# A change to a kernel

A Trainium2 kernel in raw Bass. Each change is traced through the code before it is run; then its result is given, and at the end why.

## The inputs

From the reference program:

~~~python
D_MODEL = 1024
BATCH = 1
SEQ = 512
DEPTH = 2
N_A = DEPTH // 2
N_B = DEPTH - N_A
CONV_WIDTH = 3
N_HEADS = 8
HEAD_DIM = 64
V_DIM = 2 * HEAD_DIM
D_FF = 4 * D_MODEL
Q_BLOCK = 128
EPS = 1e-6
NEG_INF = -1e30
kernel_name = "yoco_shortconv_diffattn_trunk"
_drawn_inputs = setup_inputs
def setup_inputs(seed: int = 0) -> dict:
    key = jax.random.key(seed)
    ks = jax.random.split(key, 24)
    f32 = jnp.float32
    def nrm(k, shape, scale):
        return jax.random.normal(k, shape, f32) * scale
    def gain(k, shape):
        return 1.0 + 0.02 * jax.random.normal(k, shape, f32)
    D = D_MODEL
    return {
        "x": jax.random.normal(ks[0], (BATCH, SEQ, D), f32),
        "a_norm": gain(ks[1], (N_A, D)),
        "a_w_in": nrm(ks[2], (N_A, D, 3 * D), D ** -0.5),
        "a_conv": nrm(ks[3], (N_A, CONV_WIDTH, D), CONV_WIDTH ** -0.5),
        "a_w_out": nrm(ks[4], (N_A, D, D), D ** -0.5),
        "kv_norm": gain(ks[5], (D,)),
        "w_kv": nrm(ks[6], (D, N_HEADS * 2 * HEAD_DIM + N_HEADS * V_DIM), D ** -0.5),
        "k_norm": gain(ks[7], (HEAD_DIM,)),
        "b_norm": gain(ks[8], (N_B, D)),
        "w_q": nrm(ks[9], (N_B, D, N_HEADS * 2 * HEAD_DIM), D ** -0.5),
        "q_norm": gain(ks[10], (N_B, HEAD_DIM)),
        "lam_q1": nrm(ks[11], (N_B, HEAD_DIM), 0.1),
        "lam_k1": nrm(ks[12], (N_B, HEAD_DIM), 0.1),
        "lam_q2": nrm(ks[13], (N_B, HEAD_DIM), 0.1),
        "lam_k2": nrm(ks[14], (N_B, HEAD_DIM), 0.1),
        "sub_norm": gain(ks[15], (N_B, V_DIM)),
        "w_o": nrm(ks[16], (N_B, N_HEADS * V_DIM, D), (N_HEADS * V_DIM) ** -0.5),
        "mlp_norm": gain(ks[17], (DEPTH, D)),
        "w_up": nrm(ks[18], (DEPTH, D, D_FF), D ** -0.5),
        "w_down": nrm(ks[19], (DEPTH, D_FF, D), D_FF ** -0.5),
    }
def setup_inputs(seed=0):
    import zlib
    import numpy as np
    out = dict(_drawn_inputs(seed))
    spreads = {}
    factors = {'kv_norm': 6.849,
     'k_norm': 8.0,
     'b_norm': 8.0,
     'q_norm': 8.0,
     'lam_k1': 3.357,
     'lam_q2': 3.85,
     'lam_k2': 5.641,
     'sub_norm': 8.0,
     'mlp_norm': 2.83}
    for name, (base, spread) in spreads.items():
        noise = np.random.default_rng([zlib.crc32(name.encode()), seed]).standard_normal(out[name].shape)
        drawn = base * np.exp(spread * noise) if base else spread * noise
        out[name] = __import__('jax').numpy.asarray(drawn.astype(out[name].dtype))
    for name, factor in factors.items():
        out[name] = (out[name] * factor).astype(out[name].dtype)
    return out
~~~

## The kernel

This version passes the check below. Parts that the changes do not touch are left out, as marked.

~~~python
import math
from contextlib import ExitStack
import concourse.bass as bass
from concourse import mybir
F32 = mybir.dt.float32
F32R = mybir.dt.float32r
BF16 = mybir.dt.bfloat16
ALU = mybir.AluOpType
ACT = mybir.ActivationFunctionType
AX_X = mybir.AxisListType.X
P = 128
T = 512
TB = T // P
D = 1024
KC = D // P
F = 4 * D
NQ = 4
H = 8
HD = 64
EPS = 1e-6
# ... lines 21 to 26 stand in the diff
ACC = 4
# ... lines 28 to 33 stand in the diff
S_MLP0 = S_OUT + N_OUT
S_V = S_MLP0 + NQ * 16
S_K = S_V + 8
S_Q = S_K + 8
# ... lines 38 to 44 stand in the diff
    return (n % 2) if S_Q <= n < S_WO else n % RING
def freed(n):
    if n >= S_WO and n < S_WO + 2:
# ... lines 48 to 51 left out
def at_start(i):
    return isinstance(i, int) and i == 0
# ... lines 54 to 61 left out
def build(nc, x, a_norm, a_w_in, a_conv, a_w_out, kv_norm, w_kv, k_norm, b_norm, w_q, q_norm,
          lam_q1, lam_k1, lam_q2, lam_k2, sub_norm, w_o, mlp_norm, w_up, w_down, out):
    with ExitStack() as ctx:
        def sb(name, shape, dt=F32):
            return ctx.enter_context(nc.sbuf_tensor(name, shape, dt))
        def sem(name):
            return ctx.enter_context(nc.semaphore(name))
        xT = sb("xT", [P, KC, T])
# ... lines 70 to 72 left out
        kv = sb("kv", [P, 16, T])
# ... lines 74 to 85 left out
        gains = sb("gains", [P, 5, KC])
        conv = sb("conv", [P, 3, KC])
        hg = sb("hg", [P, 3])
        hgs = sb("hgs", [P, 3])
        lamv = sb("lamv", [P, 4, HD])
        lamp = sb("lamp", [P, HD])
        lams = sb("lams", [P, 8])
        nms = sb("nms", [P, 4, TB])
        rcol = sb("rcol", [P, 4, TB])
# ... lines 95 to 103 stand in the diff
        g_a, g_m0, g_m1, g_kv, g_b = range(5)
        mix = [work[:, i * T:(i + 1) * T] for i in range(7)]
# ... lines 106 to 110 left out
        q_hi, q_lo = [ah[:, 6 + 2 * b, :] for b in range(2)], [ah[:, 7 + 2 * b, :] for b in range(2)]
        k_hi, k_lo = [ah[:, 10 + 2 * b, :] for b in range(2)], [ah[:, 11 + 2 * b, :] for b in range(2)]
        v_hi, v_lo = ah[:, 14, :].rearrange("p (t e) -> p t e", t=TB), ah[:, 15, :].rearrange("p (t e) -> p t e", t=TB)
        v_all = kv[:, 8:16, :].rearrange("p a b -> p (a b)").rearrange("p (t f) -> p t f", t=TB)
        x_tok = kv[:, 0:8, :].rearrange("p a b -> p (a b)").rearrange("p (t f) -> p t f", t=TB)
        raw_qk = [work[:, 0:T], work[:, 2 * T:3 * T]]
        sq_qk = [work[:, T:2 * T], work[:, 3 * T:4 * T]]
# ... lines 118 to 123 stand in the diff
        s_wlo = sem("s_wlo")
        s_used = sem("s_used")
        s_acc = sem("s_acc")
        s_zero = sem("s_zero")
        s_cst = sem("s_cst")
# ... lines 129 to 140 left out
        s_mix = sem("s_mix")
        s_r = sem("s_r")
# ... lines 143 to 155 stand in the diff
        s_vlo = sem("s_vlo")
        s_S = sem("s_S")
        s_mx = sem("s_mx")
        s_exp = sem("s_exp")
# ... lines 160 to 170 left out
        s_on = sem("s_on")
# ... lines 172 to 185 left out
        def _(sp):
            def load(n, src, off=0):
                if n >= RAW:
# ... lines 189 to 201 stand in the diff
                with sp.Fori(0, NQ) as q:
                    for j in range(8):
                        load(base + j, up_d[layer][:, :, bass.ds(q * D + j * P, P)], q * 16)
# ... lines 205 to 223 left out
        def _(pool):
# ... lines 225 to 233 left out
            def norm(i):
# ... lines 235 to 238 left out
                for m in range(KC):
                    pool.wait_ge(s_sq, 8 * i + m + 1)
                    nc.gpsimd.tensor_tensor(sqsum, sqsum, sqb[m % 2], ALU.add).then_inc(s_add, 1)
                    pool.wait_ge(s_add, 8 * i + m + 1)
                pool.wait_ge(s_nms, i + 1)
                nc.gpsimd.tensor_tensor(rcol[:, i, :], nms[:, i, :], mhalf[:, 0:TB], ALU.pow).then_inc(s_nrc, 1)
# ... lines 245 to 258 stand in the diff
            pool.wait_ge(s_alo, 32)
# ... lines 260 to 274 stand in the diff
            def out_lo(h):
                pool.wait_ge(s_hi, h + (8 * I_O + 1))
                nc.gpsimd.tensor_tensor(h2[:, 1, bass.ds(h, 1), :].rearrange("p a b -> p (a b)"), o_sb,
# ... lines 278 to 297 stand in the diff
            norm(NORM_M1)
        @block.tensor
        def _(pe):
            def wait_slab(n, off=0):
                pe.wait_ge(s_wlo, off + n + 1)
            def wait_acc(u, off=0):
                if u >= ACC:
                    pe.wait_ge(s_acc, off + u - ACC + 1)
            def product(bank, n, src, ks, wait_chunk=None, ks0=0, total=KC):
                s = slot(n)
                for k in ks:
                    if wait_chunk is not None:
                        wait_chunk(k)
                    for i, (w, half) in enumerate(((w_hi, 0), (w_hi, 1), (w_lo, 0))):
                        last = nc.tensor.matmul(ps[:, bank, :], w[:, s, k * P:(k + 1) * P], src(half, k),
                                                start=(k == 0 and i == 0), stop=(k == total - 1 and i == 2))
                return last
            def operand(i):
                return lambda half, k: h_of[i][:, half, k, :]
            def chunks_of(i):
                return lambda k: pe.wait_ge(s_lo, 8 * i + k + 1)
            def dense(n, u, i, first=False):
                wait_acc(u)
                wait_slab(n)
                product(u % ACC, n, operand(i), range(KC), chunks_of(i) if first else None).then_inc(s_used, 1)
# ... lines 323 to 328 left out
            def spread(bank, col, done, times=P):
                for t in range(TB):
                    last = nc.tensor.matmul(ps[:, bank, t * P:(t + 1) * P], col(t), ident[:], start=True, stop=True)
                last.then_inc(done, 1)
# ... lines 333 to 337 left out
            for t in range(TB):
                pe.wait_ge(s_x[t], 16)
                for hf in range(2):
                    for k in range(4):
                        c = (4 * hf + k) * P
                        last = nc.tensor.transpose(ps[:, 2 * t + hf, k * P:(k + 1) * P], x_tok[:, t, c:c + P], ident[:])
                    last.then_inc(s_xt, 1)
            pe.wait_ge(s_xd, TB)
# ... lines 346 to 354 stand in the diff
            def mlp(layer, base, ubase, inp, norm):
                def quarter(q, first=False, last=False):
                    for j in range(8):
                        wait_acc(ubase + j, q * 16)
# ... lines 359 to 407 left out
            def head_sums(i, sq, bank, at):
                pe.wait_ge(s_qsq, i + 1)
                if not at_start(i):
                    pe.wait_ge(s_qms, i * 2)
                for t in range(TB):
# ... lines 413 to 442 stand in the diff
                for c in range(2):
                    rows = slice(c * HD, (c + 1) * HD)
                    bank = 2 * (i % 2) + c
# ... lines 446 to 477 left out
            def out_spread(h):
                pe.wait_ge(s_ors, h + 1)
                spread(B_BC, lambda t: ors[:, 2 * t:2 * t + 1].to_broadcast([P, P]), s_obc)
# ... lines 481 to 548 stand in the diff
                    act.wait_ge(s_used, off + freed(n))
                nc.scalar.activation(w_hi[:, slot(n), :], w_raw[:, n % RAW, :], ACT.Copy).then_inc(s_whi, 1)
            def chunk_hi(i, m, g):
                nc.scalar.activation(h_of[i][:, 0, m, :], xT[:, m, :], ACT.Copy, scale=gains[:, g, m:m + 1]).then_inc(s_hi, 1)
# ... lines 553 to 556 left out
            def row_scales(count):
                act.wait_ge(s_nbc, count)
                nc.scalar.activation(rB[:], ps[:, BC, :], ACT.Copy).then_inc(s_rB, 1)
            for t in range(TB):
# ... lines 561 to 577 stand in the diff
                    row_scales(1)
                if n % 3 == 2:
                    j = n // 3
                    act.wait_ge(s_mix, 9 * (j + 1))
                    nc.scalar.activation(h2[:, 0, j, :], mix[5 + j % 2], ACT.Copy).then_inc(s_hi, 1)
# ... lines 583 to 596 stand in the diff
                            act.wait_ge(s_r, q * 8 + (32 * layer + jj + 1))
                            nc.scalar.activation(ah[:, jj, :], mix[jj % 2], ACT.Square).then_inc(s_ahi, 1)
# ... lines 599 to 608 left out
            def after0(m):
                act.wait_ge(s_acc, U_MLP0 + 56 + m + 1)
                chunk_hi(I_KV, m, g_kv)
                square(NORM_B, m)
            mlp(0, S_MLP0, U_MLP0, 2, after0)
# ... lines 614 to 653 stand in the diff
                    act.wait_ge(s_pv, h * 2 + i // 2 - 1)
                nc.scalar.activation(at_hi[i // 2][:, 0:i + 1, (i % 2) * P:(i % 2 + 1) * P],
                                     ps[:, B_AT, 0:(i + 1) * P].rearrange("p (j q) -> p j q", j=i + 1), ACT.Copy).then_inc(s_Thi, 1)
            def v_split(h):
                if not at_start(h):
                    act.wait_ge(s_pv, h * 2)
                nc.scalar.activation(v_hi, v_all[:, :, bass.ds(h * P, P)], ACT.Copy).then_inc(s_vhi, 1)
# ... lines 661 to 668 stand in the diff
                    act.wait_ge(s_ost, h)
                nc.scalar.activation(o_sb, ps[:, B_O, :], ACT.Copy).then_inc(s_oc, 1)
                nc.scalar.activation(o_sq, ps[:, B_O, :], ACT.Square).then_inc(s_oc, 1)
# ... lines 672 to 674 left out
            def next_slab(h, b):
                n = S_Q + HEAD_AHEAD + 1 + b
                off = h - b
                act.wait_ge(s_raw[n % RAW], off * 8 + 16 * (n // RAW + 1))
# ... lines 679 to 708 stand in the diff
            for m in range(KC):
                split(S_WO + m + AHEAD)
                act.wait_ge(s_acc, U_WO + m + 1)
                chunk_hi(I_M1, m, g_m1)
                square(NORM_M1, m)
            def after1(m):
# ... lines 715 to 722 left out
        def _(dve):
# ... lines 724 to 729 left out
            def split(n, off=0):
                dve.wait_ge(s_whi, off + n + 1)
                V.tensor_tensor(w_lo[:, slot(n), :], w_raw[:, n % RAW, :], w_hi[:, slot(n), :].bitcast(F32),
                                ALU.subtract).then_inc(s_wlo, 1)
            def chunk_lo(i, m, g):
                dve.wait_ge(s_hi, 8 * i + m + 1)
                V.scalar_tensor_tensor(h_of[i][:, 1, m, :], xT[:, m, :], gains[:, g, m:m + 1],
                                       h_of[i][:, 0, m, :].bitcast(F32), ALU.mult, ALU.subtract).then_inc(s_lo, 1)
            def residual(n, u, m, off=0):
                dve.wait_ge(s_used, off + n + 1)
                V.tensor_tensor(xT[:, m, :], ps[:, u % ACC, :], xT[:, m, :], ALU.add).then_inc(s_acc, 1)
            def mean_squares(i):
                dve.wait_ge(s_nst, i + 1)
                V.tensor_scalar(nms[:, i, :], ps[:, STAT, 0:2 * TB].rearrange("p (t c) -> p t c", c=2)[:, :, 0], 1.0 / D, EPS,
                                ALU.mult, ALU.add).then_inc(s_nms, 1)
            V.memset(ones2[:], 1.0).then_inc(s_cst, 1)
            V.memset(comp2[:], 0.0).then_inc(s_cst, 1)
            dve.wait_ge(s_cst, 2)
# ... lines 748 to 752 left out
            V.tensor_copy(identb[:], ident[:]).then_inc(s_cst, 1)
            for t in range(TB):
# ... lines 755 to 784 stand in the diff
                if n % 3 == 0:
                    V.tensor_tensor(cr, acc, rB[:], ALU.mult).then_inc(s_acc, 1)
                    dve.wait_ge(s_acc, n + 1)
# ... lines 788 to 794 left out
                else:
# ... lines 796 to 800 left out
                    V.tensor_tensor(z, br, t0, ALU.mult).then_inc(s_mix, 9 * (j + 1) - mixed[0])
                    mixed[0] = 9 * (j + 1)
                    dve.wait_ge(s_mix, mixed[0])
                    dve.wait_ge(s_hi, 8 * I_Z + j + 1)
                    V.tensor_tensor(h2[:, 1, j, :], z, h2[:, 0, j, :].bitcast(F32), ALU.subtract).then_inc(s_lo, 1)
            for m in range(KC):
# ... lines 807 to 812 stand in the diff
                    c = 32 * layer + j + 1
                    dve.wait_ge(s_used, q * 16 + base + j + 1)
                    if not (at_start(q) and layer == 0 and j < 2):
# ... lines 816 to 822 left out
                def quarter(q, first=False, last=False):
# ... lines 824 to 831 left out
                    for m in range(8):
                        n = base + 8 + m
                        if not (last and n + AHEAD + q * 16 >= S_END):
                            split(n + AHEAD, q * 16)
                        residual(n, ubase + 8 + m, m, q * 16)
                        if last:
                            after(m)
                quarter(0, first=True)
                with dve.Fori(1, NQ - 1) as q:
                    quarter(q)
                quarter(NQ - 1, last=True)
            def after0(m):
# ... lines 844 to 854 stand in the diff
                    dve.wait_ge(s_used, S_V + n + 1)
                    for t in range(TB):
                        V.tensor_scalar(v_all[:, t, g * T:(g + 1) * T], ps[:, (U_V + t) % ACC, :], rcol[:, NORM_B, t:t + 1], None,
# ... lines 858 to 860 left out
            def head_ms(i, b, bank, at):
                dve.wait_ge(s_qst, i + 1)
                if not (isinstance(i, int) and i < 2):
                    dve.wait_ge(s_qrs, i * 2 - 3)
                V.tensor_tensor(qms[:, b, :].rearrange("p (t c) -> p t c", c=2),
                                ps[:, bank, at:at + 8].rearrange("p (t c) -> p t c", c=2),
                                r2[:].unsqueeze(2).to_broadcast([P, TB, 2]), ALU.mult).then_inc(s_qms, 1)
                dve.wait_ge(s_qms, i * 2 + 1)
# ... lines 869 to 901 stand in the diff
                p1, p2 = p_buf[b][:, 0, 0:kw], p_buf[b][:, 1, 0:kw]
                dve.wait_ge(s_exp, h * 8 + 2 * i + 2)
                V.reciprocal(rinv[:, b, :], rsum[:, b, :]).then_inc(s_sc, 1)
# ... lines 905 to 908 left out
            def weights_lo(h, i):
                dve.wait_ge(s_Thi, h * 4 + i + 1)
                cols = slice((i % 2) * P, (i % 2 + 1) * P)
# ... lines 912 to 921 left out
            def next_slab(h, b):
                n = S_Q + HEAD_AHEAD + 1 + b
                dve.wait_ge(s_whi, h + (n - b + 1))
                V.tensor_tensor(w_lo[:, n % 2, :], w_raw[:, n % RAW, :], w_hi[:, n % 2, :].bitcast(F32),
# ... lines 926 to 961 stand in the diff
_INS = ["x", "a_norm", "a_w_in", "a_conv", "a_w_out", "kv_norm", "w_kv", "k_norm", "b_norm", "w_q", "q_norm",
        "lam_q1", "lam_k1", "lam_q2", "lam_k2", "sub_norm", "w_o", "mlp_norm", "w_up", "w_down"]
# ... lines 964 to 977 left out
~~~

## The check

Each version is built for the chip and then run in the instruction-level simulator with its race detector on. The run must end, and the outputs must be finite and agree with the reference within bounds. A version can fail by a data race, a semaphore race, a deadlock, NaN or inf, wrong values, a read of memory that it has not written, or a refusal by the build. The simulator fills memory that was never written with NaN and refuses most reads of bytes that still belong to an earlier tile.

## Change 1, to the kernel above

~~~diff
--- before.py
+++ after.py
@@ -21,6 +21,7 @@
 NEG = -1e30
 LAM_INIT = 0.8 - 0.6 * math.exp(-0.3 * 1)
 SLAB = 1024
+N_PAR = 12
 RAW = 2
 RING = 4
 AHEAD = 2
@@ -28,6 +29,8 @@
 BC, STAT = 6, 7
 B_Q, B_AT, B_O, B_BC = 4, 5, 6, 7
 HEAD_AHEAD = 2
+Q_BANK = (B_AT, B_Q)
+WO_BANK = (B_Q, 1, 2, 3, 0, 1, 2, 3)
 N_IN, N_OUT = 24, 8
 S_IN = 0
 S_OUT = S_IN + N_IN
@@ -38,7 +41,7 @@
 S_WO = S_Q + H
 S_MLP1 = S_WO + 8
 S_END = S_MLP1 + NQ * 16
-U_IN, U_OUT, U_MLP0, U_V, U_K, U_WO, U_MLP1 = 0, 24, 32, 96, 104, 114, 122
+U_IN, U_OUT, U_MLP0, U_V, U_K, U_WO, U_MLP1 = 0, 24, 32, 96, 104, 112, 120
 I_A, I_Z, I_M0, I_KV, I_Q, I_O, I_M1 = range(7)
 NORM_A, NORM_M0, NORM_B, NORM_M1 = range(4)
 def slot(n):
@@ -95,9 +98,11 @@
         r2 = sb("r2", [P, TB])
         qms = sb("qms", [P, 2, 8])
         qpw = sb("qpw", [P, 8])
+        q_scale = sb("q_scale", [P, 2, 2 * TB])
         oms = sb("oms", [P, 8])
         ors = sb("ors", [P, 8])
         nmax = sb("nmax", [P, 2, 2])
+        bias = sb("bias", [P, 2, 2])
         rsum = sb("rsum", [P, 2, 2])
         rinv = sb("rinv", [P, 2, 2])
         ps = ctx.enter_context(nc.psum_tensor("ps", [P, 8, T], F32))
@@ -118,6 +123,8 @@
         o_sb, o_sq = work[:, 2 * T:3 * T], work[:, 3 * T:4 * T]
         h_of = [h1, h2, h1, h2, h1, h2, h1]
         s_x = [sem(f"s_x{t}") for t in range(TB)]
+        s_gain_a = sem("s_gain_a")
+        s_conv = sem("s_conv")
         s_par = sem("s_par")
         s_raw = [sem(f"s_raw{i}") for i in range(RAW)]
         s_whi = sem("s_whi")
@@ -143,13 +150,14 @@
         s_ahi = sem("s_ahi")
         s_alo = sem("s_alo")
         s_lam = sem("s_lam")
-        s_qc = sem("s_qc")
         s_qsq = sem("s_qsq")
         s_qst = sem("s_qst")
         s_qms = sem("s_qms")
         s_qrs = sem("s_qrs")
         s_qbc = sem("s_qbc")
         s_qn = sem("s_qn")
+        s_khi = sem("s_khi")
+        s_klo = sem("s_klo")
         s_qhi = sem("s_qhi")
         s_qlo = sem("s_qlo")
         s_vhi = sem("s_vhi")
@@ -189,13 +197,29 @@
                     sp.wait_ge(s_wlo, off + n - RAW + 1)
                 dst = w_raw[:, n % RAW, :].rearrange("p (k c) -> p k c", k=src.shape[1])
                 sp.dma_start(dst, src).then_inc(s_raw[n % RAW], 16)
+            def small(dst, src):
+                sp.dma_start(dst, src).then_inc(s_par, 16)
+            def cols(w, c):
+                return w[:, :, c * P:(c + 1) * P]
             for t in range(TB):
                 sp.dma_start(x_tok[:, t, :], x_d[:, t, :]).then_inc(s_x[t], 16)
-            def cols(w, c):
-                return w[:, :, c * P:(c + 1) * P]
             for j in range(KC):
                 for i, part in enumerate((1, 2, 0)):
                     load(S_IN + 3 * j + i, cols(win_d, part * KC + j))
+                if j == 2:
+                    with nc.allow_non_contiguous_dma(reason="gains: one float a feature"):
+                        small(gains[:, g_m0:g_m1 + 1, :], mlp_norm.rearrange("l (k p) -> p l k", p=P))
+                        small(gains[:, g_kv, :], kv_norm.rearrange("(k p) -> p k", p=P))
+                        small(gains[:, g_b, :], b_norm.rearrange("l (k p) -> p (l k)", p=P))
+                if j == 4:
+                    with nc.allow_non_contiguous_dma(reason="gains: one float a feature"):
+                        for c in range(2):
+                            small(hg[c * HD:(c + 1) * HD, 0:1], q_norm.rearrange("l d -> d l"))
+                            small(hg[c * HD:(c + 1) * HD, 1:2], k_norm.rearrange("(d o) -> d o", o=1))
+                        small(hg[:, 2:3], sub_norm.rearrange("l d -> d l"))
+                if j == 6:
+                    for i, v in enumerate((lam_q1, lam_k1, lam_q2, lam_k2)):
+                        small(lamv[:, i, :], v.to_broadcast([P, HD]))
             for m in range(KC):
                 load(S_OUT + m, cols(wout_d, m))
             def mlp(layer, base):
@@ -245,14 +269,20 @@
             norm(NORM_A)
             norm(NORM_M0)
             norm(NORM_B)
-            def head_scale(i, b, sq):
+            def inverse_rms(i, b):
                 pool.wait_ge(s_qms, i * 2 + 2)
                 nc.gpsimd.tensor_tensor(qpw[:], qms[:, b, :], mhalf[:], ALU.pow).then_inc(s_qrs, 1)
                 pool.wait_ge(s_qrs, i * 2 + 1)
+            def k_scale(i, b, sq):
+                inverse_rms(i, b)
                 nc.gpsimd.tensor_tensor(sq.rearrange("p (t c d) -> p t c d", t=TB, c=2),
                                         qpw[:].rearrange("p (t c) -> p t c", c=2).unsqueeze(3).to_broadcast([P, TB, 2, HD]),
                                         rcol[:, NORM_B, :].unsqueeze(2).unsqueeze(3).to_broadcast([P, TB, 2, HD]),
                                         ALU.mult).then_inc(s_qrs, 1)
+            def make_q_scale(h, b):
+                inverse_rms(h + H, b)
+                nc.gpsimd.tensor_tensor(q_scale[:, b, :].rearrange("p (t c) -> p t c", c=2), qpw[:].rearrange("p (t c) -> p t c", c=2),
+                                        rcol[:, NORM_B, :].unsqueeze(2).to_broadcast([P, TB, 2]), ALU.mult).then_inc(s_qrs, 1)
             def out_scale(h):
                 pool.wait_ge(s_oms, h + 1)
                 nc.gpsimd.tensor_tensor(ors[:], oms[:], mhalf[:], ALU.pow).then_inc(s_ors, 1)
@@ -260,15 +290,16 @@
             pool.wait_ge(s_used, S_V)
             for t, b, j in zero:
                 nc.gpsimd.memset(t[b][:, j, 0:P].bitcast(F32), 0.0).then_inc(s_zero, 1)
-            for i in range(H + 2):
-                head_scale(i, i % 2, sq_qk[i % 2])
             def k_lo_part(h, b):
-                pool.wait_ge(s_qhi, h * 2 + 1)
+                pool.wait_ge(s_khi, h + 1)
                 nc.gpsimd.tensor_tensor(k_lo[b], kv[:, bass.ds(h, 1), :].rearrange("p a b -> p (a b)"), k_hi[b].bitcast(F32),
-                                        ALU.subtract).then_inc(s_qlo, 1)
-            def q_lo_part(h, b, raw):
-                pool.wait_ge(s_qhi, h * 2 + 2)
-                nc.gpsimd.tensor_tensor(q_lo[b], raw, q_hi[b].bitcast(F32), ALU.subtract).then_inc(s_qlo, 1)
+                                        ALU.subtract).then_inc(s_klo, 1)
+            for i in range(H):
+                k_scale(i, i % 2, sq_qk[i % 2])
+            for h in range(2):
+                k_lo_part(h, h)
+            for h in range(2):
+                make_q_scale(h, h)
             def v_split(h):
                 pool.wait_ge(s_vhi, h + 1)
                 nc.gpsimd.tensor_tensor(v_lo, v_all[:, :, bass.ds(h * P, P)], v_hi.bitcast(F32), ALU.subtract).then_inc(s_vlo, 1)
@@ -278,20 +309,13 @@
                                         h2[:, 0, bass.ds(h, 1), :].rearrange("p a b -> p (a b)").bitcast(F32),
                                         ALU.subtract).then_inc(s_lo, 1)
             def head(h, b, prev, nxt, far):
-                new_q = prev is not None and nxt is not None
-                if new_q:
+                if prev is not None and nxt is not None:
                     k_lo_part(nxt, 1 - b)
-                    q_lo_part(nxt, 1 - b, raw_qk[0])
+                    make_q_scale(nxt, 1 - b)
                 v_split(h)
                 if prev is not None:
                     out_scale(prev)
-                if far is not None:
-                    head_scale(far + H, b, sq_qk[0])
-                if prev is not None:
                     out_lo(prev)
-            for h in range(2):
-                k_lo_part(h, h)
-                q_lo_part(h, h, raw_qk[h])
             heads(pool, head)
             out_scale(H - 1)
             out_lo(H - 1)
@@ -346,9 +370,9 @@
             pe.wait_ge(s_xa, TB)
             for n in range(N_IN):
                 dense(S_IN + n, U_IN + n, I_A, n == 0)
-                if n == 0:
+                if n == 1:
                     norm_sums(NORM_A)
-                if n == 1:
+                if n == 2:
                     norm_spread(NORM_A)
             for m in range(KC):
                 dense(S_OUT + m, U_OUT + m, I_Z, m == 0)
@@ -413,30 +437,30 @@
                     last = nc.tensor.matmul(ps[:, bank, at + 2 * t:at + 2 * t + 2], sq[:, t * P:(t + 1) * P], comp2[:],
                                             start=True, stop=True)
                 last.then_inc(s_qst, 1)
-            def head_spread(i, sq, bank):
-                if not isinstance(i, int) or i > H + 2:
-                    pe.wait_ge(s_on, i - (H + 2))
+            def k_spread(i):
                 pe.wait_ge(s_qrs, i * 2 + 2)
-                if not at_start(i):
+                if i > 0:
                     pe.wait_ge(s_qn, i)
-                spread(bank, lambda t: sq[:, t * P:(t + 1) * P], s_qbc)
+                spread(BC, lambda t: sq_qk[i % 2][:, t * P:(t + 1) * P], s_qbc)
             for i in range(H + 2):
-                wait_acc(U_K + i)
+                if i < H:
+                    wait_acc(U_K + i)
+                bank = (U_K + i) % ACC if i < H else Q_BANK[i - H]
+                if i == H:
+                    pe.wait_ge(s_acc, U_K)
                 wait_slab(S_K + i)
                 inp = I_KV if i < H else I_Q
-                product((U_K + i) % ACC, S_K + i, operand(inp), range(0, 4), chunks_of(I_Q) if i == H else None)
+                product(bank, S_K + i, operand(inp), range(0, 3), chunks_of(I_Q) if i == H else None)
                 if i >= 1:
                     head_sums(i - 1, sq_qk[(i - 1) % 2], STAT, 0)
-                product((U_K + i) % ACC, S_K + i, operand(inp), range(4, KC), chunks_of(I_Q) if i == H else None).then_inc(s_used, 1)
-                if i >= 1:
-                    head_spread(i - 1, sq_qk[(i - 1) % 2], BC)
-            head_sums(H + 1, sq_qk[1], STAT, 0)
-            head_spread(H + 1, sq_qk[1], BC)
-            pe.wait_ge(s_qn, H + 2)
+                product(bank, S_K + i, operand(inp), range(3, KC), chunks_of(I_Q) if i == H else None).then_inc(s_used, 1)
+                if 1 <= i <= H:
+                    k_spread(i - 1)
             pe.wait_ge(s_acc, U_WO)
             def scores(h, i, b):
                 if i == 0:
-                    pe.wait_ge(s_qlo, h * 2 + 2)
+                    pe.wait_ge(s_klo, h + 1)
+                    pe.wait_ge(s_qlo, h + 1)
                 if not (at_start(h) and i < 2):
                     pe.wait_ge(s_exp, h * 8 + 2 * (i - 1))
                 kw = max((i + 1) * P, 2 * P)
@@ -481,68 +505,85 @@
             def project(h, b, ks):
                 if 0 in ks:
                     pe.wait_ge(s_wlo, h + (S_Q + 1))
-                    if not (isinstance(h, int) and h == HEAD_AHEAD):
-                        pe.wait_ge(s_qms, h * 2 + 2 * H)
+                    pe.wait_ge(s_qlo, h)
+                    pe.wait_ge(s_qsq, h + H)
                 return product(B_Q, S_Q + b, operand(I_Q), ks)
+            def project_out(m, bank, ks):
+                if 0 in ks:
+                    wait_slab(S_WO + m)
+                return product(bank, S_WO + m, operand(I_O), ks, chunks_of(I_O))
             def head(h, b, prev, nxt, far):
                 scores(h, 2, b)
                 if far is not None:
                     project(far, b, range(0, 3))
+                elif nxt is not None:
+                    pe.wait_ge(s_qlo, H)
+                    pe.wait_ge(s_qsq, 2 * H)
+                    project_out(0, B_Q, range(0, 2))
+                else:
+                    project_out(0, B_Q, range(4, 5))
+                if prev is not None and nxt is not None:
+                    pe.wait_ge(s_on, prev)
+                    head_sums(nxt + H, sq_qk[0], B_BC, 8)
                 if prev is not None:
                     values(prev, 1)
-                    if nxt is not None:
-                        head_spread(nxt + H, sq_qk[0], B_BC)
                 weights_T(h, 0)
                 scores(h, 3, b)
                 if far is not None:
                     project(far, b, range(3, 6))
+                elif nxt is not None:
+                    project_out(0, B_Q, range(2, 3))
+                else:
+                    project_out(0, B_Q, range(5, 6))
                 if prev is not None:
+                    pe.wait_ge(s_on, prev)
                     if nxt is not None:
-                        pe.wait_ge(s_qn, nxt + (H + 1))
-                    else:
-                        pe.wait_ge(s_on, prev)
+                        pe.wait_ge(s_qms, nxt * 2 + (2 * H + 1))
                     out_sums(prev)
                 weights_T(h, 1)
                 if nxt is not None:
                     scores(nxt, 0, 1 - b)
+                else:
+                    pe.wait_ge(s_exp, h * 8 + 6)
+                    project_out(1, 1, range(0, 2))
                 if far is not None:
                     project(far, b, range(6, KC)).then_inc(s_used, 1)
+                elif nxt is not None:
+                    project_out(0, B_Q, range(3, 4))
                 values(h, 0)
                 weights_T(h, 2)
                 if nxt is not None:
                     scores(nxt, 1, 1 - b)
+                else:
+                    project_out(1, 1, range(2, 4))
                 if prev is not None:
                     out_spread(prev)
-                if far is not None:
-                    pe.wait_ge(s_qc, far + (H + 1))
-                    head_sums(far + H, sq_qk[0], B_Q, 8)
                 weights_T(h, 3)
             scores(0, 0, 0)
             scores(0, 1, 0)
+            head_sums(H + 1, sq_qk[1], STAT, 0)
             heads(pe, head)
+            project_out(1, 1, range(4, 6))
             values(H - 1, 1)
+            project_out(1, 1, range(6, 7))
+            project_out(0, B_Q, range(6, 7))
             pe.wait_ge(s_on, H - 1)
             out_sums(H - 1)
-            out_spread(H - 1)
-            for m in range(KC):
-                dense(S_WO + m, U_WO + m, I_O, m == 0)
+            for m in range(2, ACC):
+                wait_acc(U_WO + m)
+                project_out(m, m, range(0, 7))
+                if m == 2:
+                    out_spread(H - 1)
+            for m in range(ACC):
+                project_out(m, WO_BANK[m], range(7, 8)).then_inc(s_used, 1)
+            for m in range(ACC, KC):
+                dense(S_WO + m, U_WO + m, I_O)
             mlp(1, S_MLP1, U_MLP1, I_M1, NORM_M1)
         @block.scalar
         def _(act):
             with nc.allow_non_contiguous_dma(reason="gains: one float a feature"):
-                def par(dst, src):
-                    act.dma_start(dst, src).then_inc(s_par, 16)
-                par(gains[:, g_a, :], a_norm.rearrange("l (k p) -> p (l k)", p=P))
-                par(gains[:, g_m0:g_m1 + 1, :], mlp_norm.rearrange("l (k p) -> p l k", p=P))
-                par(gains[:, g_kv, :], kv_norm.rearrange("(k p) -> p k", p=P))
-                par(gains[:, g_b, :], b_norm.rearrange("l (k p) -> p (l k)", p=P))
-                par(conv[:, :, :], a_conv.rearrange("l w (k p) -> p (l w) k", p=P))
-                for c in range(2):
-                    par(hg[c * HD:(c + 1) * HD, 0:1], q_norm.rearrange("l d -> d l"))
-                    par(hg[c * HD:(c + 1) * HD, 1:2], k_norm.rearrange("(d o) -> d o", o=1))
-                par(hg[:, 2:3], sub_norm.rearrange("l d -> d l"))
-                for i, v in enumerate((lam_q1, lam_k1, lam_q2, lam_k2)):
-                    par(lamv[:, i, :], v.to_broadcast([P, HD]))
+                act.dma_start(gains[:, g_a, :], a_norm.rearrange("l (k p) -> p (l k)", p=P)).then_inc(s_gain_a, 16)
+                act.dma_start(conv[:, :, :], a_conv.rearrange("l w (k p) -> p (l w) k", p=P)).then_inc(s_conv, 16)
             def split(n, off=0):
                 act.wait_ge(s_raw[n % RAW], off * (16 // RAW) + 16 * (n // RAW + 1))
                 if freed(n):
@@ -561,17 +602,17 @@
                 act.wait_ge(s_xt, 2 * t + 2)
                 nc.scalar.activation(xT[:, 4:8, t * P:(t + 1) * P],
                                      ps[:, 2 * t + 1, :].rearrange("p (k q) -> p k q", k=4), ACT.Copy).then_inc(s_xa, 1)
-            act.wait_ge(s_par, 16 * 14)
+            act.wait_ge(s_gain_a, 16)
             act.wait_ge(s_xd, TB)
             act.wait_ge(s_xa, TB)
+            chunk_hi(I_A, 0, g_a)
             split(0)
+            for m in range(1, KC):
+                chunk_hi(I_A, m, g_a)
+                if m == 5:
+                    split(1)
             for m in range(KC):
-                chunk_hi(I_A, m, g_a)
                 square(NORM_A, m)
-                if m == 3:
-                    split(1)
-            act.wait_ge(s_cst, 7)
-            nc.scalar.activation(lams[:, 2:4], lams[:, 0:2], ACT.Exp).then_inc(s_lam, 1)
             for n in range(N_IN):
                 split(n + AHEAD)
                 if n == 1:
@@ -583,14 +624,14 @@
             for m in range(KC):
                 split(S_OUT + m + AHEAD)
                 act.wait_ge(s_acc, U_OUT + m + 1)
+                if m == 0:
+                    act.wait_ge(s_par, 16 * N_PAR)
                 chunk_hi(I_M0, m, g_m0)
                 square(NORM_M0, m)
             def mlp(layer, base, ubase, count, after):
                 def quarter(q, first=False, last=False):
                     for j in range(8):
                         split(base + j + AHEAD, q * 16)
-                        if first and j == 0:
-                            pass
                         if first and j == 1:
                             row_scales(count)
                         for jj in ((0, 1) if j == 1 else () if j == 0 else (j,)):
@@ -614,40 +655,37 @@
             for n in range(8):
                 split(S_V + n + AHEAD)
                 chunk_hi(I_Q, n, g_b)
-            def square_qk(i, src, sq, count):
-                act.wait_ge(s_qc, count)
+                if n == 1:
+                    act.wait_ge(s_cst, 7)
+                    nc.scalar.activation(lams[:, 2:4], lams[:, 0:2], ACT.Exp).then_inc(s_lam, 1)
+            def k_hi_part(h, b):
+                nc.scalar.activation(k_hi[b], kv[:, bass.ds(h, 1), :].rearrange("p a b -> p (a b)"), ACT.Copy).then_inc(s_khi, 1)
+            def take_q(h, b, bank, sq):
+                nc.scalar.activation(q_hi[b], ps[:, bank, :], ACT.Copy, scale=hgs[:, 0:1]).then_inc(s_qhi, 1)
+                nc.scalar.activation(sq, ps[:, bank, :], ACT.Square).then_inc(s_qsq, 1)
+            for i in range(H):
+                split(S_K + i + AHEAD)
+                act.wait_ge(s_acc, U_K + i + 1)
                 if i >= 2:
                     act.wait_ge(s_qbc, i - 1)
-                nc.scalar.activation(sq, src, ACT.Square).then_inc(s_qsq, 1)
-            for i in range(H + 2):
-                if i != H:
-                    split(S_K + i + AHEAD - (i > H))
-                square_qk(i, raw_qk[i % 2], sq_qk[i % 2], i + 1)
-            def copy_q(h):
-                act.wait_ge(s_used, h + (S_Q + 1))
-                act.wait_ge(s_qhi, h * 2)
-                act.wait_ge(s_qlo, h * 2)
-                nc.scalar.activation(raw_qk[0], ps[:, B_Q, :], ACT.Copy).then_inc(s_qc, 1)
-                act.wait_ge(s_qbc, h + H)
-                nc.scalar.activation(sq_qk[0], ps[:, B_Q, :], ACT.Square).then_inc(s_qsq, 1)
-            def q_hi_part(h, b, raw):
-                act.wait_ge(s_qn, h + (H + 1))
-                nc.scalar.activation(q_hi[b], raw, ACT.Copy).then_inc(s_qhi, 1)
-            def k_hi_part(h, b):
-                nc.scalar.activation(k_hi[b], kv[:, bass.ds(h, 1), :].rearrange("p a b -> p (a b)"), ACT.Copy).then_inc(s_qhi, 1)
-            act.wait_ge(s_used, S_V)
-            act.wait_ge(s_qn, H)
+                nc.scalar.activation(sq_qk[i % 2], raw_qk[i % 2], ACT.Square).then_inc(s_qsq, 1)
             for h in range(2):
                 k_hi_part(h, h)
-                q_hi_part(h, h, raw_qk[h])
-            def exps(h, i):
-                act.wait_ge(s_mx, h * 4 + i + 1)
+            for h in range(2):
+                act.wait_ge(s_used, S_Q + h + 1)
+                act.wait_ge(s_cst, 12)
+                act.wait_ge(s_qbc, H + h - 1)
+                take_q(h, h, Q_BANK[h], sq_qk[h])
+                if h == 0:
+                    split(S_Q + 2)
+            def exps(h, i, b):
+                act.wait_ge(s_mx, h * 8 + 2 * i + 2)
                 if not (at_start(h) and i < 2):
                     act.wait_ge(s_T, h * 4 + i - 1)
                 kw = (i + 1) * P
                 for c in range(2):
                     nc.scalar.activation(p_buf[i % 2][:, c, 0:kw], ps[:, 2 * (i % 2) + c, 0:kw], ACT.Exp,
-                                         bias=nmax[:, i % 2, c:c + 1], accum_out=rsum[:, i % 2, c:c + 1]).then_inc(s_exp, 1)
+                                         bias=bias[:, i % 2, c:c + 1], scale=q_scale[:, b, 2 * i + c:2 * i + c + 1], accum_out=rsum[:, i % 2, c:c + 1]).then_inc(s_exp, 1)
             def weights_hi(h, i):
                 act.wait_ge(s_T, h * 4 + i + 1)
                 if not at_start(h):
@@ -661,8 +699,8 @@
             def copy_o(h):
                 act.wait_ge(s_pv, h * 2 + 2)
                 if at_start(h):
-                    act.wait_ge(s_qlo, 4)
-                    act.wait_ge(s_qbc, H + 2)
+                    act.wait_ge(s_qn, H)
+                    act.wait_ge(s_qst, H + 2)
                 else:
                     act.wait_ge(s_hi, h + 8 * I_O)
                     act.wait_ge(s_lo, h + 8 * I_O)
@@ -679,30 +717,29 @@
                 act.wait_ge(s_used, off + n - 1)
                 nc.scalar.activation(w_hi[:, n % 2, :], w_raw[:, n % RAW, :], ACT.Copy).then_inc(s_whi, 1)
             def head(h, b, prev, nxt, far):
-                new_q = prev is not None and nxt is not None
-                exps(h, 1)
-                if new_q:
+                exps(h, 1, b)
+                if prev is not None and nxt is not None:
                     k_hi_part(nxt, 1 - b)
                 if prev is not None:
                     copy_o(prev)
                 weights_hi(h, 0)
-                exps(h, 2)
-                if new_q:
-                    q_hi_part(nxt, 1 - b, raw_qk[0])
+                exps(h, 2, b)
                 v_split(h)
                 weights_hi(h, 1)
                 if nxt is not None:
                     next_slab(h, b)
-                exps(h, 3)
+                exps(h, 3, b)
                 weights_hi(h, 2)
                 if nxt is not None:
-                    exps(nxt, 0)
+                    exps(nxt, 0, 1 - b)
                 if far is not None:
-                    copy_q(far)
+                    act.wait_ge(s_used, far + (S_Q + 1))
+                    act.wait_ge(s_qst, far + H)
+                    take_q(far, b, B_Q, sq_qk[0])
                 weights_hi(h, 3)
                 if prev is not None:
                     out_hi(prev)
-            exps(0, 0)
+            exps(0, 0, 0)
             heads(act, head)
             copy_o(H - 1)
             out_hi(H - 1)
@@ -755,30 +792,25 @@
                 dve.wait_ge(s_xt, 2 * t + 1)
                 V.tensor_copy(xT[:, 0:4, t * P:(t + 1) * P],
                               ps[:, 2 * t, :].rearrange("p (k q) -> p k q", k=4)).then_inc(s_xd, 1)
-            dve.wait_ge(s_par, 16 * 14)
+            dve.wait_ge(s_gain_a, 16)
             dve.wait_ge(s_xd, TB)
             dve.wait_ge(s_xa, TB)
+            chunk_lo(I_A, 0, g_a)
             split(0)
-            for m in range(KC):
+            for m in range(1, KC):
                 chunk_lo(I_A, m, g_a)
-                if m == 3:
+                if m == 5:
                     split(1)
-            for i in range(2):
-                V.tensor_tensor_reduce(out=lamp[:], in0=lamv[:, 2 * i, :], in1=lamv[:, 2 * i + 1, :], scale=1.0, scalar=0.0,
-                                       op0=ALU.mult, op1=ALU.add, accum_out=lams[:, i:i + 1]).then_inc(s_cst, 1)
-                dve.wait_ge(s_cst, 6 + i)
-            for i, c in enumerate((HD ** -0.5, 1.0, 1.0 - LAM_INIT)):
-                V.tensor_scalar(hgs[:, i:i + 1], hg[:, i:i + 1], c, None, ALU.mult).then_inc(s_cst, 1)
-            dve.wait_ge(s_lam, 1)
-            V.tensor_tensor(lams[:, 4:5], lams[:, 3:4], lams[:, 2:3], ALU.subtract).then_inc(s_cst, 1)
-            dve.wait_ge(s_cst, 11)
-            V.tensor_scalar(lams[:, 5:6], lams[:, 4:5], -LAM_INIT, None, ALU.add).then_inc(s_cst, 1)
-            mean_squares(NORM_A)
             cr, u, t0, br = mix[0], work[:, U0:U0 + T + 2], mix[1], mix[4]
             for n in range(N_IN):
-                split(n + AHEAD)
                 if n == 0:
+                    split(AHEAD)
+                    mean_squares(NORM_A)
+                    split(1 + AHEAD)
                     dve.wait_ge(s_rB, 1)
+                    dve.wait_ge(s_conv, 16)
+                elif n > 1:
+                    split(n + AHEAD)
                 j = n // 3
                 acc = ps[:, (U_IN + n) % ACC, :]
                 dve.wait_ge(s_used, n + 1)
@@ -807,6 +839,8 @@
                 split(S_OUT + m + AHEAD)
                 residual(S_OUT + m, U_OUT + m, m)
                 dve.wait_ge(s_acc, U_OUT + m + 1)
+                if m == 0:
+                    dve.wait_ge(s_par, 16 * N_PAR)
                 chunk_lo(I_M0, m, g_m0)
             def mlp(layer, base, ubase, norm, scales, after):
                 def unit(j, q):
@@ -844,11 +878,24 @@
                 dve.wait_ge(s_acc, U_MLP0 + 56 + m + 1)
                 chunk_lo(I_KV, m, g_kv)
             mlp(0, S_MLP0, U_MLP0, NORM_M0, 2, after0)
+            def lambda_and_gains():
+                for i in range(2):
+                    V.tensor_tensor_reduce(out=lamp[:], in0=lamv[:, 2 * i, :], in1=lamv[:, 2 * i + 1, :], scale=1.0, scalar=0.0,
+                                           op0=ALU.mult, op1=ALU.add, accum_out=lams[:, i:i + 1]).then_inc(s_cst, 1)
+                    dve.wait_ge(s_cst, 6 + i)
+                for i, c in enumerate((HD ** -0.5, 1.0, 1.0 - LAM_INIT)):
+                    V.tensor_scalar(hgs[:, i:i + 1], hg[:, i:i + 1], c, None, ALU.mult).then_inc(s_cst, 1)
+                dve.wait_ge(s_lam, 1)
+                V.tensor_tensor(lams[:, 4:5], lams[:, 3:4], lams[:, 2:3], ALU.subtract).then_inc(s_cst, 1)
+                dve.wait_ge(s_cst, 11)
+                V.tensor_scalar(lams[:, 5:6], lams[:, 4:5], -LAM_INIT, None, ALU.add).then_inc(s_cst, 1)
             for n in range(8):
                 split(S_V + n + AHEAD)
                 if n == 0:
                     mean_squares(NORM_B)
                 chunk_lo(I_Q, n, g_b)
+                if n == 1:
+                    lambda_and_gains()
                 if n % 4 == 3:
                     g = n // 4
                     dve.wait_ge(s_nrc, NORM_B + 1)
@@ -869,33 +916,39 @@
                 V.tensor_scalar(qms[:, b, :], qms[:, b, :], EPS, None, ALU.add).then_inc(s_qms, 1)
             def k_norm_step(i):
                 dve.wait_ge(s_qbc, i + 1)
-                V.scalar_tensor_tensor(kv[:, i, :] if i < H else raw_qk[i % 2], raw_qk[i % 2], hgs[:, 1:2] if i < H else hgs[:, 0:1],
-                                       ps[:, BC, :], ALU.mult, ALU.mult).then_inc(s_qn, 1)
-            for i in range(H + 2):
-                if i != H:
-                    split(S_K + i + AHEAD - (i > H))
+                V.scalar_tensor_tensor(kv[:, i, :], raw_qk[i % 2], hgs[:, 1:2], ps[:, BC, :], ALU.mult, ALU.mult).then_inc(s_qn, 1)
+            def q_lo_part(h, b, bank):
+                dve.wait_ge(s_qhi, h + 1)
+                dve.wait_ge(s_qsq, h + (H + 1))
+                V.scalar_tensor_tensor(q_lo[b], ps[:, bank, :], hgs[:, 0:1], q_hi[b].bitcast(F32),
+                                       ALU.mult, ALU.subtract).then_inc(s_qlo, 1)
+            for i in range(H):
+                split(S_K + i + AHEAD)
                 if i >= 1:
                     head_ms(i - 1, (i - 1) % 2, STAT, 0)
                 dve.wait_ge(s_used, S_K + i + 1)
                 if i >= 2:
                     dve.wait_ge(s_qn, i - 1)
                 V.tensor_copy(raw_qk[i % 2], ps[:, (U_K + i) % ACC, :]).then_inc(s_acc, 1)
-                dve.wait_ge(s_acc, U_K + i + 1)
-                V.memset(lamp[:, 0:1], 0.0).then_inc(s_qc, 1)
                 if i >= 1:
                     k_norm_step(i - 1)
-            head_ms(H + 1, 1, STAT, 0)
-            k_norm_step(H + 1)
-            def normalise_q(i):
-                dve.wait_ge(s_qbc, i + 1)
-                V.scalar_tensor_tensor(raw_qk[0], raw_qk[0], hgs[:, 0:1], ps[:, B_BC, :], ALU.mult, ALU.mult).then_inc(s_qn, 1)
-            def row_max(h, i):
+            head_ms(H - 1, 1, STAT, 0)
+            q_lo_part(0, 0, Q_BANK[0])
+            k_norm_step(H - 1)
+            split(S_Q + 2)
+            head_ms(H, 0, STAT, 0)
+            q_lo_part(1, 1, Q_BANK[1])
+            def row_max(h, i, hb):
                 b = i % 2
                 kw = (i + 1) * P
+                if i == 0:
+                    dve.wait_ge(s_qrs, h * 2 + (2 * H + 2))
                 dve.wait_ge(s_S, h * 4 + i + 1)
                 if not (at_start(h) and i < 2):
                     dve.wait_ge(s_exp, h * 8 + 2 * i - 2)
                 V.tensor_reduce(nmax[:, b, :], ps[:, 2 * b:2 * b + 2, 0:kw], AX_X, ALU.max, negate=True).then_inc(s_mx, 1)
+                dve.wait_ge(s_mx, h * 8 + 2 * i + 1)
+                V.tensor_tensor(bias[:, b, :], nmax[:, b, :], q_scale[:, hb, 2 * i:2 * i + 2], ALU.mult).then_inc(s_mx, 1)
             def weights(h, i):
                 b = i % 2
                 kw = (i + 1) * P
@@ -926,36 +979,37 @@
                                 ALU.subtract).then_inc(s_wlo, 1)
             def head(h, b, prev, nxt, far):
                 weights(h, 0)
-                row_max(h, 2)
+                row_max(h, 2, b)
                 if prev is not None and nxt is not None:
-                    normalise_q(nxt + H)
+                    head_ms(nxt + H, 1 - b, B_BC, 8)
                 weights_lo(h, 0)
                 weights(h, 1)
-                row_max(h, 3)
+                row_max(h, 3, b)
                 weights_lo(h, 1)
                 if prev is not None:
                     out_ms(prev)
                 weights(h, 2)
                 if nxt is not None:
-                    row_max(nxt, 0)
+                    row_max(nxt, 0, 1 - b)
                     next_slab(h, b)
                 weights_lo(h, 2)
                 weights(h, 3)
                 if nxt is not None:
-                    row_max(nxt, 1)
+                    row_max(nxt, 1, 1 - b)
                 if prev is not None:
                     out_norm(prev)
                 if far is not None:
-                    head_ms(far + H, b, B_Q, 8)
+                    q_lo_part(far, b, B_Q)
                 weights_lo(h, 3)
-            row_max(0, 0)
-            row_max(0, 1)
+            row_max(0, 0, 0)
+            row_max(0, 1, 0)
+            head_ms(H + 1, 1, STAT, 0)
             heads(dve, head)
             out_ms(H - 1)
             out_norm(H - 1)
             for m in range(KC):
                 split(S_WO + m + AHEAD)
-                residual(S_WO + m, U_WO + m, m)
+                residual(S_WO + m, WO_BANK[m], m)
                 dve.wait_ge(s_acc, U_WO + m + 1)
                 chunk_lo(I_M1, m, g_m1)
             mlp(1, S_MLP1, U_MLP1, NORM_M1, 3, lambda m: None)
~~~

### Trace

1. The hunks in diff order.
 - Constants: `N_PAR`, `Q_BANK` (banks 5, 4), `WO_BANK`, and `U_WO`, `U_MLP1` now 112, 120.
 - Buffers `q_scale`, `bias`. Semaphores `s_gain_a`, `s_conv`, `s_khi`, `s_klo` come in and `s_qc` goes.
 - SP: small parameter loads placed between slab loads.
 - Pool: `k_scale`, `make_q_scale`, `k_lo_part`; q_lo moves to DVE.
 - PE: NORM_A sums one unit later, K/Q loop banks, `project_out` inside the heads, a new W_O tail.
 - ACT: start-up order, lambda Exp moved, `take_q` from PSUM, `exps` with scale and bias.
 - DVE: start-up order, `lambda_and_gains`, `q_lo_part`, `row_max` with bias, `residual` with `WO_BANK`.

2. Slab numbers: S_OUT=24, S_MLP0=32, S_V=96, S_K=104, S_Q=112, S_WO=120, S_MLP1=128. Accumulator units: K uses 104..111, so `s_acc` is 112 after K. That equals the new U_WO; eight W_O residuals give 120, the new U_MLP1.

3. Does `s_par` reach 16*12? j==2 issues 3 loads, j==4 issues 2*2+1=5, j==6 issues 4, so 12. Both ACT and DVE wait for 192 at m==0 of the output product, before `g_m0`, `g_kv`, `g_b`, `hg` or `lamv` is read. `g_a` and `conv` have their own full-16 waits. Closed.

4. Can start-up block? PE `dense(2)` needs `s_wlo` 3. DVE does split(0), split(1), `split(AHEAD)` before `mean_squares`, so 3 is reached. `norm_sums` follows dense(1) and `norm_spread` follows dense(2). DVE then does split(3), for which ACT runs split(3) at n=1 before `row_scales(1)`. n=1 skips its split and n=2 does split(4). It advances.

5. Lambda: DVE raises `s_cst` to 6 and 7, then the gains to 10. ACT waits 7 after chunk_hi 1 and raises `s_lam`; DVE goes on to 11 and 12. ACT waits 12 before `take_q` reads `hgs`. Ordered.

6. K/Q loop, i=8: bank 5, slab 112, whose split DVE does at i=6. `head_sums(7)` needs `s_qsq` 8 and `s_qms` 14, from head_ms(6) at i=7. `k_spread(7)` needs `s_qrs` 16 and `s_qn` 7. ACT `take_q(0)` waits `s_used` 113 and `s_qbc` 7, which frees `sq_qk[0]`. At i=9, bank 4, `head_sums(8)` needs `s_qsq` 9 and `s_qms` 16; both come. `take_q(1)` waits `s_qbc` 8. Is `k_hi_part(0)` and `(1)` ordered after the write of `kv`? ACT has seen `s_qbc` 6; k_spread(5) waited `s_qn` 5, so k_norm 0 and 1 are done.

7. `row_max` makes two increments per tile: wait h*8+2i+1, then `exps` waits h*8+2i+2. The overwrite of `bias[:, b]` follows `s_exp` h*8+2i-2. `make_q_scale(nxt)` overwrites the previous head's scales only after head_ms(nxt+H), which DVE issues after weights(prev, 3) and so after that head's exps. Scaling the row maximum by a positive `q_scale` keeps the bias the true negative maximum. Sound.

8. Project chain, far=3 at h=1: waits `s_qlo` 3 and `s_qsq` 11, both produced at the end of head 0 with no need of PE head 1. Bank 4 takes no other start=True now that `head_sums` writes `B_BC`. `project_out(0, B_Q, ...)` runs k=0,1 then 2 then 3 in head 6, 4 then 5 in head 7, then 6. Its slab 120 needs `s_wlo` 121, given by DVE `next_slab` at h=5. `project_out(1, 1, range(0, 2))` waits `s_exp` 62, freeing bank 1, and `s_wlo` 122, given at h=6. These hold.

9. How many splits has DVE done when `heads` ends? The prologue covers slabs 0..114, giving `s_wlo` 115. `next_slab` runs when `nxt is not None`, h=0..6, slabs 115..121. Its own wait, `dve.wait_ge(s_whi, h + (n - b + 1))`, reads 122 at h=6, agreeing. So `s_wlo` is 122 at the end of the heads.

10. The PE tail is
 `for m in range(2, ACC): wait_acc(U_WO + m); project_out(m, m, range(0, 7))`
 and only afterwards
 `for m in range(ACC): project_out(m, WO_BANK[m], range(7, 8)).then_inc(s_used, 1)`.
 `wait_acc(114)` and `wait_acc(115)` ask for `s_acc` 111 and 112, already there. `project_out` with 0 in `ks` calls `wait_slab(S_WO + m)`: `s_wlo` 123 for m=2 and 124 for m=3.

11. Who gives 123 and 124? DVE after the heads runs `out_ms(H - 1)`, `out_norm(H - 1)`, then per m `split(S_WO + m + AHEAD)` and `residual(S_WO + m, WO_BANK[m], m)`. At m=0 it splits 122 (`s_wlo` 123), then `residual` waits `dve.wait_ge(s_used, off + n + 1)`, that is `s_used` 121. Split 123 is at m=1, behind this wait.

12. Who gives `s_used` 121? Before the tail it is 120 (slabs 0..119). The earlier `project_out` calls in the heads carry no `then_inc`. Number 121 belongs to the k=7 product of m=0, which PE issues after the m=3 product. PE therefore holds at `s_wlo` 124 while DVE holds at `s_used` 121. Each needs the other, whatever the timing.

13. Could ACT break it? ACT's loop does split(122), then waits `s_acc` 113, which is DVE's m=0 residual, before its split(123). It joins the cycle and after the heads only DVE's `split` raises `s_wlo`. No other printed path gives a 124th increment.

14. An earlier cycle is likely too: `out_spread(H - 1)` is issued after the m=2 product, which needs `s_wlo` 123, while DVE splits slab 122 only after `out_norm(H - 1)`. The body of `out_norm` is left out, so its wait on the spread is not shown. The cycle of steps 11 and 12 does not need it.

15. Weighing: start-up, parameter counts, Q scaling and bank handoffs close. The W_O tail asks for slab 123 before the first `s_used` that lets DVE split it, with a look-ahead of only two slabs. This holds on every schedule, and no earlier fault was found in the printed lines. The forecast is a deadlock at the end of attention.

Verdict before the run: it deadlocks (chance of passing: 4 in 100).

### Result

The version deadlocked.

~~~text
DeadlockException: Deadlock detected!
simulate(): machine quiescent with 11 timeline(s) still parked — deadlock:
  Core 0: DVE waits for PE, PE waits for DVE.
  The program has branches, so an instruction said to be still to come may never run.
  Core 0: DVE is stuck at I-8868 (TensorScalarPtr, kernel.py:974): s_obc (Sem157) is 7 and must be >= 8. PE I-4555 (Matmult, kernel.py:355) would add 1, but comes 25 instructions after I-4523, where PE is stuck.
  Core 0: PE is stuck at I-4523 (EventSemaphore, just before kernel.py:336): s_wlo (Sem110) is 122 and must be >= 123. DVE I-8870 (TensorTensor, kernel.py:769) would add 1, but comes 1 instruction after I-8868, where DVE is stuck; 53 more instructions would add to it.
  Core 0: ACT is stuck at I-7100 (Activation, kernel.py:712): s_on (Sem158) is 7 and must be >= 8. DVE I-8868 (TensorScalarPtr, kernel.py:974) would add 1, but DVE is stuck at it.
  Core 0: PL is stuck at I-791 (TensorTensor, kernel.py:308): s_hi (Sem118) is 47 and must be >= 48. ACT I-7100 (Activation, kernel.py:712) would add 1, but 
~~~

## Trying a fix

Step 14 names this cycle: DVE holds in `out_norm` at `s_obc` 8, PE before slab 122 at `s_wlo` 123. Steps 11 and 12's cycle follows for slab 123. Both splits must precede `out_norm`/`out_hi`. Separately, `residual` folds `WO_BANK[0]` 4 to bank 0; mended too.

~~~diff
--- before.py
+++ after.py
@@ -743,7 +743,10 @@
             heads(act, head)
             copy_o(H - 1)
+            for m in range(AHEAD, ACC):
+                split(S_WO + m)
             out_hi(H - 1)
             for m in range(KC):
-                split(S_WO + m + AHEAD)
+                if m + AHEAD >= ACC:
+                    split(S_WO + m + AHEAD)
                 act.wait_ge(s_acc, U_WO + m + 1)
                 chunk_hi(I_M1, m, g_m1)
@@ -773,7 +776,7 @@
                 V.scalar_tensor_tensor(h_of[i][:, 1, m, :], xT[:, m, :], gains[:, g, m:m + 1],
                                        h_of[i][:, 0, m, :].bitcast(F32), ALU.mult, ALU.subtract).then_inc(s_lo, 1)
-            def residual(n, u, m, off=0):
+            def residual(n, u, m, off=0, bank=None):
                 dve.wait_ge(s_used, off + n + 1)
-                V.tensor_tensor(xT[:, m, :], ps[:, u % ACC, :], xT[:, m, :], ALU.add).then_inc(s_acc, 1)
+                V.tensor_tensor(xT[:, m, :], ps[:, u % ACC if bank is None else bank, :], xT[:, m, :], ALU.add).then_inc(s_acc, 1)
             def mean_squares(i):
                 dve.wait_ge(s_nst, i + 1)
@@ -1007,8 +1010,11 @@
             heads(dve, head)
             out_ms(H - 1)
+            for m in range(AHEAD, ACC):
+                split(S_WO + m)
             out_norm(H - 1)
             for m in range(KC):
-                split(S_WO + m + AHEAD)
-                residual(S_WO + m, WO_BANK[m], m)
+                if m + AHEAD >= ACC:
+                    split(S_WO + m + AHEAD)
+                residual(S_WO + m, U_WO + m, m, bank=WO_BANK[m])
                 dve.wait_ge(s_acc, U_WO + m + 1)
                 chunk_lo(I_M1, m, g_m1)
~~~

Slabs 122 and 123 go to ring slots 2 and 3, which the heads do not use, so `s_wlo` reaches 124 before DVE waits for the spread. The loops resume at slab 124, and each slab is still split once. The residual of m=0 now reads bank 4. The left-out body of `freed` likely asks for `s_used` 119 and 120, both reached. Left-out bank uses and a value fault hidden by the deadlock remain the risks. Chance of passing: 84 in 100.

The patched version passed the check.

The run confirms that the patched order ends with right values; the patched version was not run on a chip. It cures the deadlock. "Both splits must precede `out_norm`/`out_hi`" is too strong: only slab 122's has to. Slab 124 is still split at m=2, as in the failing version. By the printed order, issuing `out_spread(H - 1)` before PE's wait for slab 122, and the k=7 product of m=0 before its wait for slab 123, would end the deadlock too; that was not run. The `residual` hunk was not tested alone; `freed` was a guess.

## Why change 1 failed

The deciding rule comes from the code and the message: an increment queued behind a wait that depends on it never arrives. Before the change PE issued `out_spread(H - 1)` ahead of every W_O product, and each `dense` raised `s_used` before the next slab wait, so a look-ahead of two was enough. A chip would hang too; the Trainium skill's hang page names unsatisfiable semaphore waits as a usual cause.

The trace in hindsight. The forecast was right. Steps 9 to 12 found the missing look-ahead, but step 14 held the pair that stopped.
- Step 12, "PE therefore holds at `s_wlo` 124 while DVE holds at `s_used` 121": PE held at 123, DVE at `s_obc` 8.
- Step 13, "then waits `s_acc` 113": ACT stopped earlier, at `s_on` 8.
- Step 15, "bank handoffs close": `residual` reads `ps[:, u % ACC, :]`, and `WO_BANK[0]` is 4, so it takes bank 0 while the product is in bank 4. No run showed this fault by itself; the patched version passes the bank without the modulus.

Step 14 rested on the left-out body of `out_norm`; the message settles that doubt.

To carry over. When products are issued ahead of the increments that once paced the weight splits, list each queue's order and check that no increment which a slab wait needs is queued behind a wait that can be met only after that slab wait. When a helper is passed a bank instead of a unit number, check for a modulus still inside it.
